# A change to a kernel

A Trainium2 kernel in Tile for eight cores. Each change is traced through the code before it is run; then its result is given, and at the end why.

## The inputs

From the reference program:

~~~python
D_MODEL = 1024
BATCH = 1
SEQ = 1024
DEPTH = 1
HEAD_DIM = 64
RWKV_HEADS = 16
RWKV_DIM = RWKV_HEADS * HEAD_DIM
DECAY_LORA = 64
AAA_LORA = 64
GATE_LORA = 160
GN_EPS = HEAD_DIM * 1e-5
RWKV_IN = 3 * RWKV_DIM + DECAY_LORA + AAA_LORA + GATE_LORA
DIL_GROUPS = ((128, 1), (512, 4), (2048, 16))
HEADS_PER_GROUP = 4
ATTN_HEADS = 3 * HEADS_PER_GROUP
ATTN_DIM = ATTN_HEADS * HEAD_DIM
ATTN_OUT_DIM = HEADS_PER_GROUP * HEAD_DIM
IN_SPLITS = (RWKV_DIM, RWKV_DIM, RWKV_DIM, DECAY_LORA, AAA_LORA, GATE_LORA,
             ATTN_DIM, ATTN_DIM, ATTN_DIM, D_MODEL, D_MODEL)
N_IN = RWKV_IN + 3 * ATTN_DIM + 2 * D_MODEL
MEM_LEN = 256
XATTN_HEADS = 4
XATTN_HEAD_DIM = D_MODEL // XATTN_HEADS
FFN_DIM = 4 * D_MODEL
NORM_EPS = 1e-6
kernel_name = 'hybrid_rwkv7_dilated_alibi_gated'
~~~

## The kernel

This version passes the check below. Parts that the changes do not touch are left out, as marked.

~~~python
import math
import numpy as np
import ml_dtypes
import concourse.bass as bass
from concourse import mybir
ALL = ("core_a", "core_b", "hbm")
BF = mybir.dt.bfloat16
F32 = mybir.dt.float32
F16 = mybir.dt.float16
A = mybir.AluOpType
AF = mybir.ActivationFunctionType
AX = mybir.AxisListType
ds = bass.ds
NEG = -1.0e30
CDEC = math.exp(-0.5)
# ... lines 16 to 21 left out
def _consts():
    I = np.eye(128, dtype=np.float32)
    i = np.arange(128)
    same = (i[:, None] // 64) == (i[None, :] // 64)
    j64 = np.arange(64)
    r = (i % 64)[:, None]
    MX = (j64[None, :] < r).astype(np.float32)
    MXT = (j64[None, :] > r).astype(np.float32)
    Minc = (j64[None, :] >= r).astype(np.float32)
    I64 = (j64[None, :] == r).astype(np.float32)
# ... lines 32 to 50 left out
def kernel(tc, ins, outs):
    nc = tc.nc
    pe, dve, act, pool_e, sp = nc.tensor, nc.vector, nc.scalar, nc.gpsimd, nc.sync
    G8 = [list(range(8))]
    pid = sp.partition_id()
    hj = pid // 2
    pid_g = pool_e.partition_id()
    par_g = pid_g % 2
    cdram = nc.inline_tensor(_consts(), name="ktab_consts")
    bdram = nc.inline_tensor(_bias(), name="ktab_bias")
    w_in = ins["w_in"]
    const_cm = tc.sbuf_pool(name="const", bufs=1)
    const = const_cm.__enter__()
    wp_cm = tc.sbuf_pool(name="wpost", bufs=1)
    wp = wp_cm.__enter__()
    psum_cm = tc.psum_pool(name="psum", bufs=8)
    psum = psum_cm.__enter__()
    early_cm = tc.sbuf_pool(name="early", bufs=1)
    early = early_cm.__enter__()
    fill_cm = tc.sbuf_pool(name="fill", bufs=1)
    fill = fill_cm.__enter__()
    sta_cm = tc.sbuf_pool(name="sta", bufs=1)
    sta = sta_cm.__enter__()
    cnt = [0]
    def T(pool, shape, dt=BF, tag=None, bufs=None):
        cnt[0] += 1
        nm = "t%d" % cnt[0]
        kw = {}
        if tag is not None:
            kw["tag"] = tag
        if bufs is not None:
            kw["bufs"] = bufs
        return pool.tile(shape, dt, name=nm, **kw)
    def ps(shape=(128, 512), dt=F32):
        return T(psum, list(shape), dt, tag="ps", bufs=6)
    def psf(shape=(128, 512), dt=F32):
        return T(psum, list(shape), dt, tag="pf", bufs=2)
# ... lines 88 to 130 stand in the diff
    g2b = T(fill, [128, 128])
    for w_ in (w2p, a2p, g2b):
# ... lines 133 to 138 stand in the diff
    wat1 = T(fill, [128, 8, 64])
# ... lines 140 to 145 stand in the diff
                     ins["xa_wkv"][0, :, ds(pid * 128 + 1024 * q, 128)].rearrange("(k p) c -> p k c", p=128))
    wg = []
    for q in range(4):
        w_ = T(wp, [128, 8, 512], tag="wr", bufs=8)
        sp.dma_start(w_[:], wslice(5664 + 512 * q, 512))
# ... lines 151 to 160 stand in the diff
        else:
            dve.tensor_tensor_reduce(junk[:], src, src, 1.0, 0.0, A.mult, A.add, ss)
# ... lines 163 to 179 stand in the diff
            for k in range(4):
                pe.transpose(p_[:, k, :], xs[:, 512 * h4 + 128 * k:512 * h4 + 128 * k + 128], idn if idn is not None else id16[:])
            d_ = dst(h4)
            if h4 == 0:
                dve.tensor_tensor(d_, p_[:], gcol[0][:, 0:4].unsqueeze(2).to_broadcast([128, 4, 128]), A.mult)
            else:
                for k in range(4):
                    act.activation(d_[:, k, :], p_[:, k, :], AF.Copy, scale=gcol[1][:, 4 + k:5 + k])
    def sumsq2(src, ss):
        jk = T(const, [128, 512], tag="junk", bufs=2)
        act.activation(jk[:], src[:, 0:512], AF.Square, accum_out=ss[:, 0:1])
# ... lines 191 to 235 stand in the diff
    omu = T(const, [128, 6], F32)
    dve.tensor_scalar(omu[:], mu6, -1.0, 1.0, A.mult, A.add)
    hw0 = T(const, [128, 1], F32)
    ha0 = T(const, [128, 1], F32)
# ... lines 240 to 260 stand in the diff
            p_ = ps()
            for k in range(8):
                r_ = nTk(k, 4 * hh, 4) if ntok == 1024 else nTp[:, k, :]
# ... lines 264 to 404 stand in the diff
    def copy_out(dst, src):
        flip[0] ^= 1
        if flip[0]:
            act.activation(dst, src, AF.Copy)
# ... lines 409 to 435 stand in the diff
    kva = T(const, [128, 8, 512], F16)
    yA = T(const, [128, 8, 64])
    yT = T(const, [128, 8, 128], F16)
    pool_e.memzero(yA[64:128])
    py_t = []
    def v1proj():
        pv1 = psf([128, 8, 64])
        for t in range(8):
            for k in range(8):
                pe.matmul(pv1[:, t, :], lhsT=nTk(k, t, 1)[:, 0, :], rhs=wat1[:, k, :], start=(k == 0), stop=(k == 7))
        act.activation(v1[:], pv1[:], AF.Copy)
    def v23proj():
        pv2 = psf([128, 4, 128])
        for t in range(4):
            for k in range(8):
                pe.matmul(pv2[:, t, :], lhsT=nTp[:, k, 128 * t:128 * t + 128], rhs=wat8[:, k, 384:512], start=(k == 0), stop=(k == 7))
        act.activation(v23[:], pv2[:], AF.Copy)
    def glora(hh, lo2, lo1g, gsb, bon):
        h5 = slice(512 * hh, 512 * hh + 512)
        p_ = psf()
        pe.matmul(p_[:], lhsT=g2a[:], rhs=lo1g[:, h5], start=True, stop=False)
        pe.matmul(p_[:], lhsT=g2b[:], rhs=lo2[:, h5], start=False, stop=True)
        act.activation(gsb[:, h5], p_[:], AF.Copy)
        p_ = psf()
        pe.matmul(p_[:], lhsT=onesbd, rhs=rk_[:, h5], start=True, stop=True)
        dve.tensor_tensor(bon[:, h5], p_[:], pv[:, h5], A.mult)
    def kvproj():
        p_ = psf()
        for k in range(8):
            pe.matmul(p_[:, 0:256], lhsT=wkv[:, k, 0:128], rhs=mnT[:, k, :], start=(k == 0), stop=(k == 7))
        for t in range(2):
            for k in range(8):
                pe.matmul(p_[:, 256 + 128 * t:384 + 128 * t], lhsT=mnT[:, k, 128 * t:128 * t + 128], rhs=wkv[:, k, 128:256],
                          start=(k == 0), stop=(k == 7))
        act.activation(kvm[:], p_[:], AF.Copy)
        with tc.collective(replica_groups=G8, shared_outs=[kva[:]], sems=1) as cc:
            (recv,) = cc.sems
            inc = cc.remote_dma_broadcast_einops(kva[:], kvm[:], remote_sem=recv, repeat="R p f -> S p R f")
            cc.wait_inc(recv, inc, acquire=[kva[:]])
    att = {}
    def att_s(t):
# ... lines 477 to 484 left out
        S = SB([128, 1280], F32, tag="S1", bufs=1)
# ... lines 486 to 491 left out
        for gq, (q_, k_, k0, n, b0, o0) in enumerate(specs):
# ... lines 493 to 501 left out
    def att_t(t):
# ... lines 503 to 505 left out
        for b0 in range(0, nblk, 8):
            nb = min(8, nblk - b0)
            p_ = psf([128, 8, 128], BF)
            for b in range(nb):
                pe.transpose(p_[:, b, :], Pm[:, 128 * (b0 + b):128 * (b0 + b) + 128], ident)
            copy_out(PT[:, b0:b0 + nb, :], p_[:, 0:nb, :])
        att[t].append(PT)
    def att_o(t):
# ... lines 514 to 518 left out
        po = psf([128, 64])
        for b in range(nblk):
            pe.matmul(po[:], lhsT=PT[:, b, :], rhs=vs[b], start=(b == 0), stop=(b == nblk - 1))
        yo = SB([128, 64], tag="yo", bufs=2)
        dve.tensor_scalar(yo[:], po[:], sm[:], None, A.mult)
        pe.transpose(py_t[0][:, t, :], yo[:], ident)
    def g_pre():
        lo2 = E(dt=F16)
        pool_e.memzero(lo2[:])
        lo1g = E((128, 1024), F16, "lg", 1)
        shift_l(pool_e, 1, lo1g)
        shift_l(pool_e, 2, lo2, 32)
        gsb = E(dt=F16)
        bon = E(dt=F16)
        act.activation(lo1g[:], lo1g[:], AF.Tanh, scale=0.5)
        dve.tensor_scalar(lo1g[:], lo1g[:], 0.5, 0.5, A.mult, A.add)
        act.activation(lo2[0:32, :], lo2[0:32, :], AF.Tanh, scale=0.5)
        dve.tensor_scalar(lo2[0:32, :], lo2[0:32, :], 0.5, 0.5, A.mult, A.add)
        return lo2, lo1g, gsb, bon
    for lev in range(5):
        nxt = []
        for gi in range(2):
            X, XT, tt = TT[gi]
            Xn = CH("X", 4)
            cp_a(Xn[:], grp(g_(XT), g_(X), 0)[:])
            XTn = None
            if lev < 4:
                XTn = CH("XT", 4)
# ... lines 547 to 555 stand in the diff
        elif lev == 3:
            att_t(0)
            att_s(1)
        else:
            att_o(0)
            gl = g_pre()
            gsb, bon = gl[2:]
        for gi in range(2):
            Xn, XTn, tt = nxt[gi]
            ttn = CH("TT", 4)
            dve.tensor_tensor(ttn[:], grp(g_(Xn), g_(tt), 0)[:], tt[:], A.add)
            TT[gi] = [Xn, XTn, ttn]
    side = []
    for gi in range(2):
        c0 = 8 * gi
        if gi == 1:
            att_t(1)
            glora(0, *gl)
        AakT = CH("AakT", 1)
        dve.tensor_tensor(AakT[:], grp(f_(Kt), f_(At), c0)[:], bc(MXT), A.mult)
        arb = CH("arb")
        dve.tensor_tensor(arb[:], grp(f_(Bt), f_(Rt), c0)[:], bc(Minc), A.mult)
        ark = CH("ark")
        dve.tensor_tensor(ark[:], grp(f_(Kt), f_(Rt), c0)[:], bc(Minc), A.mult)
        toks = []
        for src, tg_ in ((At, "atok"), (Bt, "btok"), (Kt, "ktok"), (pv3, "vtok")):
            dt_ = F16 if tg_ == "vtok" else BF
            idn = id16[:] if tg_ == "vtok" else ident
            p_ = ps([128, 8, 64], dt_)
            for u in range(8):
                for hp in HP:
                    pe.transpose(p_[hp, u, :], src[hp, c0 + u, :], idn[hp, hp])
            d_ = CH(tg_, 1 if tg_ == "atok" else 2, dt_)
            cp_a(d_[:], p_[:])
            toks.append(d_)
        atok, btok, ktok, vtok = toks
        akv = CH("akv", 1)
        cp_a(akv[:], grp(g_(AakT), g_(vtok), 0)[:])
# ... lines 594 to 604 stand in the diff
    dve.tensor_scalar(bon[:], bon[:], c_gnb, None, A.add)
    ybf = E((128, 1024), BF, "lg", 1)
    act.preload_act_table_set("natural_log_exp_and_others")
    gst = {}
    def gn_a(q, py):
        act.activation(ybf[:, 256 * q:256 * q + 256], py[:, 4 * (q % 2):4 * (q % 2) + 4, :].rearrange("p a b -> p (a b)"), AF.Copy)
    def gn_b(q):
        gst[q] = ps([128, 2, 256])
        pe.matmul(gst[q][:, 0, :], lhsT=Cmat, rhs=ybf[:, 256 * q:256 * q + 256], start=True, stop=True)
        sq = E([128, 256], BF, "gsq", 2)
        act.activation(sq[:], gst[q][:, 0, :], AF.Square)
        gst[q, 1] = sq
    def gn_c(q):
        pc = gst[q]
        h4 = slice(256 * q, 256 * q + 256)
        pe.matmul(pc[:, 1, :], lhsT=J64, rhs=gst[q, 1][:], start=True, stop=True)
        rs = E([128, 256], F32, "grs", 2)
        act.activation(rs[:], pc[:, 1, :], AF.Ln, bias=epsg[:])
        act.activation(rs[:], rs[:], AF.Exp, scale=-0.5)
        yn = E([128, 256], F16, "gyn", 2)
        dve.tensor_tensor(yn[:], pc[:, 0, :], rs[:], A.mult)
        dve.scalar_tensor_tensor(yn[:], yn[:], c_gnw, bon[:, h4], A.mult, A.add)
        dve.tensor_tensor(yT[:, 2 * q:2 * q + 2, :], yn[:].rearrange("p (a b) -> p a b", b=128),
                          gsb[:, h4].rearrange("p (a b) -> p a b", b=128), A.mult)
    Sprev = None
    py = None
    for c in range(16):
        arb, ark, btok, ktok, vtok, gb, m0, qt = side[c // 8]
        u = c % 8
        if c < 15:
            pn = ps([128, 64])
            for hp in HP:
                pe.matmul(pn[hp], lhsT=btok[hp, u, :], rhs=gb[hp, u, :], start=True, stop=False)
                pe.matmul(pn[hp], lhsT=ktok[hp, u, :], rhs=vtok[hp, u, :], start=False, stop=(Sprev is None))
            if Sprev is not None:
                for hp in HP:
                    pe.matmul(pn[hp], lhsT=m0[hp, u, :], rhs=Sprev[hp], start=False, stop=True)
            Sn = SB([128, 64], tag="S", bufs=4)
            dve.tensor_scalar(Sn[:], pn[:], Pc[:, c:c + 1], None, A.mult)
        if c % 8 == 0:
            py = ps([128, 8, 64])
        for hp in HP:
            y_ = py[hp, u, :]
            pe.matmul(y_, lhsT=gb[hp, u, :], rhs=arb[hp, u, :], start=True, stop=False)
            pe.matmul(y_, lhsT=vtok[hp, u, :], rhs=ark[hp, u, :], start=False, stop=(Sprev is None))
            if Sprev is not None:
                pe.matmul(y_, lhsT=Sprev[hp], rhs=qt[hp, u, :], start=False, stop=True)
# ... lines 652 to 654 left out
        elif c == 1:
            att_o(1)
        elif c == 5:
            att_t(2)
        elif c == 6:
            att_s(3)
        elif c == 9:
            att_o(2)
        elif c == 11:
            att_t(3)
        elif c == 14:
            att_o(3)
        if c % 4 == 3:
            gn_a(c // 4, py)
        if c in (5, 9, 13):
            gn_b((c - 5) // 4)
        if c in (7, 11, 15):
            gn_c((c - 7) // 4)
    gn_b(3)
    gn_c(3)
    act.activation(yA[0:64], py_t[0][:].rearrange("p t (b i) -> p (t b) i", i=64), AF.Copy)
    man.__exit__(None, None, None)
    man = tc.manual_schedule(engines={mybir.EngineType.PE, mybir.EngineType.Activation})
    man.__enter__()
    yR = T(const, [128, 8, 128], F16)
    yAR = T(const, [128, 8, 64])
    with tc.collective(replica_groups=G8, shared_outs=[yAR[:], yR[:]], sems=2) as cc:
        ia = cc.remote_dma_broadcast_einops(yAR[:], yA[:], remote_sem=cc.sems[0], rearrange="R p S f -> S p R f")
        ib = cc.remote_dma_broadcast_einops(yR[:], yT[:], remote_sem=cc.sems[1], rearrange="R p S f -> S p R f")
        cc.wait_inc(cc.sems[0], ia, acquire=[yAR[:]])
        cc.wait_inc(cc.sems[1], ib, acquire=[yR[:]])
# ... lines 686 to 700 stand in the diff
        src = ins[name][0].rearrange("(k p) c -> p k c", p=128)
        for hh in range(2):
            pl = pool[hh] if pool else wp
            w_ = T(pl, [128, 4, 1024], tag="wr", bufs=8)
            if gate:
                pool_e.tensor_copy(w_[0:1, 0, 0:1], yR[0:1, 0, 0:1])
            sp.dma_start(w_[:], src[:, 4 * hh:4 * hh + 4, :])
            r.append(w_)
        return lambda k: r[k // 4][:, k % 4, :]
    pat = T(wp, [128, 4, 1024])
    pool_e.memzero(pat[64:128])
    sp.dma_start(pat[0:64], ins["p_attn"][0].rearrange("(j p) c -> p j c", p=64))
    w_pr = wmat("p_rwkv")
    w_o = wmat("w_out")
    w_q = wmat("xa_wq", gate=True)
    w_xo = wmat("xa_wo", gate=True)
    stb_cm.__exit__(None, None, None)
    fill_cm.__exit__(None, None, None)
    early_cm.__exit__(None, None, None)
    late_cm = tc.sbuf_pool(name="late", bufs=1, reuse_waits="tile")
    late = late_cm.__enter__()
    gfin = T(late, [128, 1024])
    sp.dma_start(gfin[:], ins["norm_final_g"][:].unsqueeze(0).to_broadcast([128, 1024]))
    w1 = []
    for f in range(8):
        w_ = T(late, [128, 8, 512], tag="w1", bufs=8)
        pool_e.tensor_copy(w_[0:1, 0, 0:1], yR[0:1, 0, 0:1])
        sp.dma_start(w_[:], ins["ffn_w1"][0, :, 512 * f:512 * f + 512].rearrange("(k p) c -> p k c", p=128))
        w1.append(w_)
    w2 = []
    w2src = ins["ffn_w2"][0].rearrange("(q p) c -> p q c", p=128)
    for f in range(8):
        w_ = T(wp, [128, 4, 1024], tag="wr", bufs=8)
        sp.dma_start(w_[:], w2src[:, 4 * f:4 * f + 4, :])
        w2.append(w_)
    merged = T(late, [128, 1024], F16, tag="act1", bufs=2)
    for hh in range(2):
        h5 = slice(512 * hh, 512 * hh + 512)
        pb = ps()
        for j in range(4):
            pe.matmul(pb[:], lhsT=atT[:, j, :], rhs=pat[:, j, h5],
# ... lines 742 to 751 left out
        p_ = ps([128, 8, 128], F16)
# ... lines 753 to 757 left out
        for hh in range(2):
# ... lines 759 to 763 left out
    def norm_T(h, gcol):
        ss = T(const, [128, 2], F32, tag="ss", bufs=4)
        sumsq2(h[:], ss)
        rstd_of(ss[:, 0:1], ss[:, 0:1])
        xs = T(late, [128, 1024], F16, tag="act1", bufs=2)
# ... lines 769 to 776 left out
    for hh, p_ in enumerate(tokmat(mT, w_o, 8)):
        h5 = slice(512 * hh, 512 * hh + 512)
# ... lines 779 to 782 left out
        p_ = ps([128, 4, 128])
# ... lines 784 to 792 left out
        p_ = ps([128, 2, 256])
# ... lines 794 to 808 left out
        p_ = ps([128, 4, 128])
# ... lines 810 to 816 left out
    for hh, p_ in enumerate(tokmat(oT, w_xo, 8)):
        h5 = slice(512 * hh, 512 * hh + 512)
        dve.tensor_tensor(h2[:, h5], p_[:], h1[:, h5], A.add)
    hb = T(late, [128, 1024], tag="act1", bufs=2)
    for hh in range(2):
        h5 = slice(512 * hh, 512 * hh + 512)
# ... lines 823 to 830 left out
    for f in range(8):
        p_ = ps([128, 4, 128])
# ... lines 833 to 835 left out
        r_ = T(late, [128, 4, 128], tag="relu", bufs=2)
# ... lines 837 to 840 left out
        for hh in range(2):
            pe.matmul(pf[hh][:], lhsT=uT[:, f, :], rhs=w2[f // 4][:, f % 4, 512 * hh:512 * hh + 512], start=(f == 0), stop=(f == 31))
    h3 = T(late, [128, 1024], F32, tag="h", bufs=2)
    for hh in range(2):
        h5 = slice(512 * hh, 512 * hh + 512)
# ... lines 846 to 849 left out
    of = T(late, [128, 1024])
    ev = [T(late, [128, 8, 512], tag="w1", bufs=8) for _ in range(2)]
    for hh in range(2):
        h5 = slice(512 * hh, 512 * hh + 512)
        dve.scalar_tensor_tensor(of[:, h5], h3[:, h5], ssf[:, 0:1], gfin[:, h5], A.mult, A.mult)
    with tc.collective(replica_groups=G8, shared_outs=[ev[0][:], ev[1][:]], sems=2) as cc:
        incs = [cc.remote_dma_broadcast_einops(ev[q][:], of[:, 512 * q:512 * q + 512], remote_sem=cc.sems[q], repeat="R p f -> S p R f") for q in range(2)]
        for q in range(2):
            cc.wait_inc(cc.sems[q], incs[q], acquire=[ev[q][:]])
    for hh in range(2):
# ... lines 860 to 864 left out
~~~

## The check

Each version is built for the chip and then run in the instruction-level simulator with its race detector on. The run must end, and the outputs must be finite and agree with the reference within bounds. A version can fail by a data race, a semaphore race, a deadlock, NaN or inf, wrong values, a read of memory that it has not written, or a refusal by the build. The simulator fills memory that was never written with NaN and refuses most reads of bytes that still belong to an earlier tile. Tile gives a tile its slot at its first write; tiles of one tag take their slots in the order in which the code first writes them, while other ready work may be reordered; a deadlock over slots is found when the kernel is built. The race detector takes semaphore waits and drains, with what follows from them, as order. Queue order serves between TensorE's matmuls and transposes, except in the row-tile case below; on another engine it does not order a compute instruction's write after an earlier compute instruction's read, whatever the distance. It also counts as data races, when nothing orders them, two engines on one PSUM bank and 32-partition quadrant, reads included; two matmuls from different row tiles of one tiling mode into one bank and quadrant; and two Pool instructions in which different Q7 cores both read or both write the same 16 partitions, the cores being counted from each operand's start partition. A wait on an engine's compute instruction covers its earlier compute instructions. Most reads of SBUF or PSUM bytes last written under another tensor's name are refused, padding included.

## Change 1, to the kernel above

~~~diff
--- before.py
+++ after.py
@@ -88,43 +88,46 @@
     def wslice(c0, n):
         return w_in[0, :, c0].rearrange("(k p) c -> p k c", p=128) if not isinstance(c0, int) else \
             w_in[0, :, c0:c0 + n].rearrange("(k p) c -> p k c", p=128)
-    x_my = T(const, [128, 1024])
-    sp.dma_start(x_my[:], ins["x"][0, ds(pid * 128, 128), :])
+    def E(shape=(128, 1024), dt=BF, tag=None, bufs=None):
+        return T(early, list(shape), dt, tag=tag, bufs=bufs)
+    def E2(shape=(128, 1024), dt=BF):
+        return T(sta, list(shape), dt, tag="e2", bufs=10)
+    def SA(shape, dt=BF, tag=None, bufs=None):
+        return T(sta, list(shape), dt, tag=tag, bufs=bufs)
+    xt = [E2() for _ in range(8)]
+    def load_x(r):
+        sp.dma_start(xt[r][:], ins["x"][0, 128 * r:128 * r + 128, :])
+    load_x(0)
+    load_x(1)
     cst = T(const, [128, 768])
     act.dma_start(cst[:], cdram[:, :])
     ident = cst[:, 0:128]
     MX, MXT, Minc, I64 = (cst[:, 128 + 64 * q:192 + 64 * q] for q in range(4))
     onesbd, J64, Cmat = (cst[:, 384 + 128 * q:512 + 128 * q] for q in range(3))
-    id16 = T(const, [128, 128], F16)
-    dve.tensor_copy(id16[:], ident)
     rowa = T(const, [8, 128])
     act.dma_start(rowa[:], ins["norm_mix_g"][0, :].rearrange("(k p) -> k p", p=128))
-    rows = T(const, [45, 128])
-    pool_e.memzero(rows[:])
-    pcola = ps([128, 8], BF)
-    pe.transpose(pcola[:], rowa[:], ident[0:8, 0:8])
-    cola = T(const, [128, 8], F32)
-    act.activation(cola[:], pcola[:], AF.Copy)
-    colba = T(const, [128, 8])
-    dve.tensor_copy(colba[:], pcola[:])
+    load_x(2)
+    load_x(3)
     wlora = T(wp, [128, 8, 288], tag="wr", bufs=8)
     sp.dma_start(wlora[:], wslice(3072, 288))
     wrkv = T(wp, [128, 8, 384], tag="wr", bufs=8)
-    for q in (1, 0, 2):
+    def load_rkv(q):
         sp.dma_start(wrkv[:, :, 128 * q:128 * q + 128], wslice(ds(pid * 128 + 1024 * q, 128), 128))
-    for q, n in enumerate(("norm_mix_g", "norm_x_g", "norm_mem_g", "norm_ffn_g")):
-        sp.dma_start(rows[8 * q:8 * q + 8, :], ins[n][0, :].rearrange("(k p) -> k p", p=128))
-    for q, n in enumerate(("w0", "a0", "k_k", "k_a", "gn_w", "gn_b")):
-        sp.dma_start(rows[32 + q:33 + q, :], ins[n][:, :])
-    sp.dma_start(rows[38:39, :], ins["r_k"][0, :, :].rearrange("h d -> (h d)").unsqueeze(0))
-    nTh = [T(wp, [128, 8, 4, 128], F16, tag="wr", bufs=8) for _ in range(2)]
+    for r in (4, 5):
+        load_x(r)
+    load_rkv(1)
+    for r in (6, 7):
+        load_x(r)
+    rows = T(const, [45, 128])
+    pool_e.memzero(rows[:])
     mu = ins["shift_mu"]
     for q in range(3):
         sp.dma_start(rows[39 + q:40 + q, :], mu[:, ds(pid * 128 + 1024 * q, 128)])
     sp.dma_start(rows[42:44, :], mu[0, 3072:3328].rearrange("(a b) -> a b", b=128))
     sp.dma_start(rows[44:45, 0:32], mu[:, 3328:3360])
-    memt = T(fill, [128, 2, 1024], tag="mb", bufs=1)
-    sp.dma_start(memt[:], ins["mem"][0].rearrange("(t p) d -> p t d", p=128))
+    for q, n in enumerate(("w0", "a0", "k_k", "k_a", "gn_w", "gn_b")):
+        sp.dma_start(rows[32 + q:33 + q, :], ins[n][:, :])
+    sp.dma_start(rows[38:39, :], ins["r_k"][0, :, :].rearrange("h d -> (h d)").unsqueeze(0))
     w2p = T(fill, [128, 128])
     a2p = T(fill, [128, 128])
     g2a = T(fill, [128, 128])
@@ -133,6 +136,11 @@
         pool_e.memzero(w_[:])
     sp.dma_start(w2p[0:64, :], ins["w2"][0])
     sp.dma_start(a2p[64:128, :], ins["a2"][0])
+    load_rkv(0)
+    load_rkv(2)
+    for q, n in enumerate(("norm_mix_g", "norm_x_g", "norm_mem_g", "norm_ffn_g")):
+        sp.dma_start(rows[8 * q:8 * q + 8, :], ins[n][0, :].rearrange("(k p) -> k p", p=128))
+    nTh = [T(wp, [128, 4, 8, 128], F16, tag="wr", bufs=8) for _ in range(2)]
     sp.dma_start(g2a[:], ins["g2"][0, 0:128, :])
     sp.dma_start(g2b[0:32, :], ins["g2"][0, 128:160, :])
     wat8 = T(wp, [128, 8, 512], tag="wr", bufs=8)
@@ -140,6 +148,10 @@
     Q0, K0, V0 = 3360, 3360 + 768, 3360 + 1536
     for slot, (base, g) in enumerate(((Q0, 0), (Q0, 1), (K0, 2), (K0, 1), (K0, 0), (Q0, 2), (V0, 1), (V0, 2), (V0, 0))):
         sp.dma_start(wat8[:, :, 64 * slot:64 * slot + 64] if slot < 8 else wat1[:], wslice(ds(hj * 64 + base + 256 * g, 64), 64))
+    memt = T(fill, [128, 2, 1024])
+    sp.dma_start(memt[:], ins["mem"][0].rearrange("(t p) d -> p t d", p=128))
+    biasT = T(fill, [128, 1280], F32)
+    sp.dma_start(biasT[:], bdram[ds(pid, 1), :, :].rearrange("a p c -> (a p) c"))
     wkv = T(fill, [128, 8, 256])
     for q in range(2):
         sp.dma_start(wkv[:, :, 128 * q:128 * q + 128],
@@ -151,10 +163,17 @@
         wg.append(w_)
         if q == 1:
             nTp = T(wp, [128, 8, 512], F16, tag="wr", bufs=8)
-    biasT = T(fill, [128, 1280], F32, tag="mb", bufs=1)
-    sp.dma_start(biasT[:], bdram[ds(pid, 1), :, :].rearrange("a p c -> (a p) c"))
-    act.preload_act_table_set("natural_log_exp_and_others")
-    g_mix = (colba, cola)
+    x_my = T(const, [128, 1024])
+    sp.dma_start(x_my[:], ins["x"][0, ds(pid * 128, 128), :])
+    act.preload_act_table_set("exp_and_others")
+    def col(v, dt=F32, n=1):
+        c = T(const, [128, n], dt)
+        dve.memset(c[:], v)
+        return c
+    epsc, epsg, onec, mhalf = col(1e-6), col(64 * 1e-5), col(1.0), col(-0.5)
+    lnc = col(8.0 * math.log(2.0))
+    id16 = T(const, [128, 128], F16)
+    pid4 = pid_g % 4
     def sumsq(src, ss, eng, junk):
         if eng == "act":
             act.activation(junk[:], src, AF.Square, accum_out=ss)
@@ -163,17 +182,9 @@
     def rstd_of(ss, out, n=1024.0, eps=1e-6):
         act.activation(out, ss, AF.Ln, scale=1.0 / n, bias=epsc[:])
         act.activation(out, out, AF.Exp, scale=-0.5)
-    epsc = T(const, [128, 1], F32)
-    dve.memset(epsc[:], 1e-6)
-    epsg = T(const, [128, 1], F32)
-    dve.memset(epsg[:], 64 * 1e-5)
-    onec = T(const, [128, 1], F32)
-    mhalf = T(const, [128, 1], F32)
-    dve.memset(mhalf[:], -0.5)
-    dve.memset(onec[:], 1.0)
-    lnc = T(const, [128, 1], F32)
-    dve.memset(lnc[:], 8.0 * math.log(2.0))
-    junk = T(const, [128, 1024], tag="junk", bufs=2)
+    def pool_rstd(ss, n):
+        pool_e.tensor_scalar(ss, ss, 1.0 / 1024, 1e-6, A.mult, A.add)
+        pool_e.tensor_tensor(ss, ss, mhalf[:].to_broadcast([128, n]), A.pow)
     def to_T(xs, dst, gcol, ps=ps, idn=None, dt=F16):
         for h4 in range(2):
             p_ = ps([128, 4, 128], dt)
@@ -191,45 +202,86 @@
         jk2 = T(const, [128, 512], tag="junk", bufs=2)
         dve.tensor_tensor_reduce(jk2[:], src[:, 512:1024], src[:, 512:1024], 1.0, 0.0, A.mult, A.add, ss[:, 1:2])
         dve.tensor_tensor(ss[:, 0:1], ss[:, 0:1], ss[:, 1:2], A.add)
-    ssx = T(const, [128, 2], F32, tag="ss", bufs=4)
-    sumsq2(x_my[:], ssx)
-    rstd_of(ssx[:, 0:1], ssx[:, 0:1])
-    xsm = T(fill, [128, 1024], F16, tag="xs", bufs=1)
-    dve.tensor_scalar(xsm[:], x_my[:], ssx[:, 0:1], None, A.mult)
-    nm = [T(const, [128, 4, 128], F16) for _ in range(2)]
-    to_T(xsm, lambda h4: nm[h4][:], g_mix)
-    def gather(dst, src):
-        with tc.collective(replica_groups=G8, shared_outs=[dst], sems=1) as cc:
-            (recv,) = cc.sems
-            inc = cc.remote_dma_broadcast_einops(dst, src, remote_sem=recv, repeat="R p f -> S p R f")
-            cc.wait_inc(recv, inc, acquire=[dst])
-    def nmk(k):
-        return nm[k // 4][:, k % 4, :]
     def nTk(k, r0, nr):
-        return nTh[k // 4][:, r0:r0 + nr, k % 4, :]
-    lr = T(const, [128, 384], F16)
+        return nTh[r0 // 4][:, r0 % 4:r0 % 4 + nr, k, :]
+    lr = T(const, [128, 256], F16)
     pool_e.memzero(lr[:])
-    lrA = T(early, [128, 8, 384], F16)
-    flat = [(nTh[q][:].rearrange("p r k t -> p r (k t)"), nm[q][:].rearrange("p k t -> p (k t)")) for q in range(2)] + [(lrA[:], lr[:])]
-    with tc.collective(replica_groups=G8, shared_outs=[nTh[0][:], nTh[1][:], lrA[:]], sems=3) as cc:
-        def send(q):
-            return cc.remote_dma_broadcast_einops(flat[q][0], flat[q][1], remote_sem=cc.sems[q], repeat="R p f -> S p R f")
-        incs = [send(0), send(1)]
+    qz = [E([128, 512], F16) for _ in range(3)]
+    for q in range(3):
+        pool_e.memzero(qz[q][:])
+    rmask = SA([128, 512])
+    dve.memset(rmask[:], 1.0)
+    dve.memset(rmask[:, 0:512:64], 0.0)
+    P = SA([128, 16, 66])
+    dve.memset(P[:, :, 0:2], 1.0)
+    man = tc.manual_schedule(engines={mybir.EngineType.PE, mybir.EngineType.Activation, mybir.EngineType.DVE, mybir.EngineType.Pool})
+    man.__enter__()
+    ss8 = T(const, [128, 8], F32)
+    xs8 = {}
+    def sq_pair(p):
+        sumsq(xt[2 * p][:], ss8[:, 2 * p:2 * p + 1], "act", T(const, [128, 1024], tag="junk", bufs=2))
+        sumsq(xt[2 * p + 1][:], ss8[:, 2 * p + 1:2 * p + 2], "dve", T(const, [128, 1024], tag="junk", bufs=2))
+        pool_rstd(ss8[:, 2 * p:2 * p + 2], 2)
+    def scale_pair(p):
+        for r in (2 * p, 2 * p + 1):
+            xs8[r] = SA([128, 1024], F16, "xs", 3)
+        pool_e.tensor_scalar(xs8[2 * p][:], xt[2 * p][:], ss8[:, 2 * p:2 * p + 1], 1.0, A.mult, A.mult)
+        dve.tensor_scalar(xs8[2 * p + 1][:], xt[2 * p + 1][:], ss8[:, 2 * p + 1:2 * p + 2], None, A.mult)
+    def tr_pair(p):
+        for r in (2 * p + 1, 2 * p):
+            p_ = psf([128, 8, 128], F16)
+            for k in range(8):
+                pe.transpose(p_[:, k, :], xs8[r][:, 128 * k:128 * k + 128], id16[:])
+            if r % 2:
+                dve.tensor_tensor(nTh[r // 4][:, r % 4], p_[:], colba[:].unsqueeze(2).to_broadcast([128, 8, 128]), A.mult)
+            else:
+                for k in range(8):
+                    act.activation(nTh[r // 4][:, r % 4, k, :], p_[:, k, :], AF.Copy, scale=cola[:, k:k + 1])
+    def acc(w, c0, n, hh):
         p_ = ps()
-        for b, n in ((0, 128), (1, 128), (2, 32)):
-            for k in range(8):
-                pe.matmul(p_[0:n, 128 * b:128 * b + 128], lhsT=wlora[:, k, 128 * b:128 * b + n], rhs=nmk(k), start=(k == 0), stop=(k == 7))
-        act.activation(lr[:, 0:256], p_[:, 0:256], AF.Copy)
-        act.activation(lr[0:32, 256:384], p_[0:32, 256:384], AF.Copy)
-        incs.append(send(2))
-        for q, t_ in enumerate((nTh[0], nTh[1], lrA)):
-            cc.wait_inc(cc.sems[q], incs[q], acquire=[t_[:]])
-    pcol = ps([128, 45], BF)
+        for k in range(8):
+            pe.matmul(p_[0:n, :], lhsT=w[:, k, c0:c0 + n], rhs=nTk(k, 4 * hh, 4), start=(k == 0), stop=(k == 7))
+        return p_
+    def shift(p_, hh, q, out, prev):
+        m = mu6[:, q:q + 1]
+        r_ = SA([128, 512], F32, "shr", 2)
+        act.activation(r_[:], p_[:], AF.Copy, scale=omu[:, q:q + 1])
+        o = 512 * hh
+        if hh == 0:
+            dve.tensor_copy(out[:, 0:1], r_[:, 0:1])
+        else:
+            dve.scalar_tensor_tensor(out[:, 512:513], prev[:, 511:512], m, r_[:, 0:1], A.mult, A.add)
+        dve.scalar_tensor_tensor(out[:, o + 1:o + 512], p_[:, 0:511], m, r_[:, 1:512], A.mult, A.add)
+    dve.tensor_copy(id16[:], ident)
+    pcola = ps([128, 8], BF)
+    pe.transpose(pcola[:], rowa[:], ident[0:8, 0:8])
+    wu = ps()
+    for q in range(10):
+        pe.matmul(wu[:], lhsT=ident, rhs=cst[:, 0:512], start=True, stop=True)
+    cola = T(const, [128, 8], F32)
+    colba = T(const, [128, 8])
+    sq_pair(0)
+    act.activation(cola[:], pcola[:], AF.Copy)
+    dve.tensor_copy(colba[:], cola[:])
+    sq_pair(1)
+    scale_pair(0)
+    tr_pair(0)
+    scale_pair(1)
+    sq_pair(2)
+    tr_pair(1)
+    l_, k_, r_p, v_ = [None, None], [None, None], [None, None], [None, None]
+    scale_pair(2)
+    sq_pair(3)
+    l_[0] = acc(wlora, 0, 128, 0)
+    tr_pair(2)
+    scale_pair(3)
+    k_[0] = acc(wrkv, 128, 128, 0)
+    tr_pair(3)
+    pcol = psf([128, 45], BF)
     pe.transpose(pcol[:], rows[:], ident[0:45, 0:45])
     cols = T(const, [128, 45], F32)
     dve.tensor_copy(cols[:], pcol[:])
     colb = T(const, [128, 32])
-    dve.tensor_copy(colb[:], pcol[:, 0:32])
     _, g_x, g_mem, g_ffn = ((colb[:, 8 * q:8 * q + 8], cols[:, 8 * q:8 * q + 8]) for q in range(4))
     c_w0, c_a0, c_kk, c_ka, c_gnw, c_gnb, c_rk = (cols[:, 32 + q:33 + q] for q in range(7))
     mu6 = cols[:, 39:45]
@@ -240,21 +292,134 @@
     nkk = T(const, [128, 1], F32)
     hka = T(const, [128, 1], F32)
     ohka = T(const, [128, 1], F32)
-    dve.tensor_scalar(hw0[:], c_w0, 0.5, None, A.mult)
-    dve.tensor_scalar(ha0[:], c_a0, 0.5, None, A.mult)
-    dve.tensor_scalar(nkk[:], c_kk, -1.0, None, A.mult)
-    dve.tensor_scalar(hka[:], c_ka, 0.5, None, A.mult)
-    dve.tensor_scalar(ohka[:], c_ka, -0.5, 1.0, A.mult, A.add)
-    mnT = T(fill, [128, 8, 256], F16)
-    ssm = T(const, [128, 2], F32, tag="ss", bufs=4)
-    for t in range(2):
-        jk = T(const, [128, 1024], tag="junk", bufs=2)
-        sumsq(memt[:, t, :], ssm[:, t:t + 1], "act", jk)
-    rstd_of(ssm[:], ssm[:])
-    for t in range(2):
-        xs = T(fill, [128, 1024], F16, tag="xs", bufs=1)
-        dve.tensor_scalar(xs[:], memt[:, t, :], ssm[:, t:t + 1], None, A.mult)
-        to_T(xs, lambda h4: mnT[:, 4 * h4:4 * h4 + 4, 128 * t:128 * t + 128], g_mem)
+    pool_e.tensor_scalar(hw0[:], c_w0, 0.5, 1.0, A.mult, A.mult)
+    pool_e.tensor_scalar(ha0[:], c_a0, 0.5, 1.0, A.mult, A.mult)
+    pool_e.tensor_scalar(nkk[:], c_kk, -1.0, 1.0, A.mult, A.mult)
+    pool_e.tensor_scalar(hka[:], c_ka, 0.5, 1.0, A.mult, A.mult)
+    pool_e.tensor_scalar(ohka[:], c_ka, -0.5, 1.0, A.mult, A.add)
+    pool_e.tensor_copy(colb[:], cols[:, 0:32])
+    H5 = (slice(0, 512), slice(512, 1024))
+    lo1 = E2(dt=F16)
+    ta = E2(dt=F16)
+    pk = E2(dt=F16)
+    kkn = E2()
+    sq = E2()
+    mx = [E2([128, 512], F32) for _ in range(2)]
+    rinv = E2()
+    kf = E2(dt=F16)
+    Pinv = E2([128, 16, 64])
+    s_ = SA([128, 1024], F16)
+    cum = SA([128, 1024], F32)
+    cum3 = cum[:].rearrange("p (c i) -> p c i", i=64)
+    Pc = E([128, 16], F32)
+    At, Bt, Kt, Rt = (E([128, 16, 64]) for _ in range(4))
+    pv = E(dt=F16)
+    rk_ = E(dt=F16)
+    def c3(t_, hh):
+        return t_[:, H5[hh]].rearrange("p (c i) -> p c i", i=64)
+    def lo(hh):
+        shift(l_[hh], hh, 3, lo1, l_[0])
+        act.activation(lo1[0:64, H5[hh]], lo1[0:64, H5[hh]], AF.Tanh)
+    def kk(hh):
+        shift(k_[hh], hh, 1, pk, k_[0])
+        dve.tensor_scalar(kkn[:, H5[hh]], pk[:, H5[hh]], nkk[:], None, A.mult)
+        act.activation(sq[:, H5[hh]], kkn[:, H5[hh]], AF.Square)
+    def up(hh):
+        for w_, d_, b_ in ((w2p, s_, hw0), (a2p, ta, ha0)):
+            p_ = psf()
+            pe.matmul(p_[:], lhsT=w_[:], rhs=lo1[:, H5[hh]], start=True, stop=True)
+            act.activation(d_[:, H5[hh]], p_[:], AF.Tanh, scale=0.5, bias=b_[:])
+        pool_e.tensor_scalar(s_[:, H5[hh]], s_[:, H5[hh]], 1.0, 1.0, A.mult, A.add)
+        pool_e.tensor_scalar(kf[:, H5[hh]], ta[:, H5[hh]], hka[:], ohka[:], A.mult, A.add)
+        pool_e.tensor_scalar(ta[:, H5[hh]], ta[:, H5[hh]], -0.5, -0.5, A.mult, A.add)
+    def cumP(hh):
+        c8 = slice(8 * hh, 8 * hh + 8)
+        dve.tensor_tensor_scan(cum[:, H5[hh]], rmask[:], s_[:, H5[hh]], 0.0, A.mult, A.add)
+        act.activation(P[:, c8, 2:66], cum3[:, c8], AF.Exp, scale=-0.5 * CDEC)
+        act.activation(Pinv[:, c8], cum3[:, c8], AF.Exp, scale=0.5 * CDEC)
+        act.activation(Pc[:, c8], cum3[:, c8, 63:64].rearrange("p c i -> p (c i)"), AF.Exp, scale=-0.5 * CDEC)
+    def onesq(hh):
+        p_ = psf()
+        pe.matmul(p_[:], lhsT=onesbd, rhs=sq[:, H5[hh]], start=True, stop=True)
+        dve.tensor_scalar(mx[hh][:], p_[:], 1e-24, None, A.max)
+    def norm_k(hh):
+        act.activation(mx[hh][:], mx[hh][:], AF.Ln, scale=65536.0)
+        act.activation(rinv[:, H5[hh]], mx[hh][:], AF.Exp, scale=-0.5, bias=lnc[:])
+        c8 = slice(8 * hh, 8 * hh + 8)
+        dve.tensor_tensor(kkn[:, H5[hh]], kkn[:, H5[hh]], rinv[:, H5[hh]], A.mult)
+        dve.tensor_tensor(At[:, c8], c3(kkn, hh), P[:, c8, 1:65], A.mult)
+        dve.tensor_tensor(ta[:, H5[hh]], ta[:, H5[hh]], kkn[:, H5[hh]], A.mult)
+        dve.tensor_tensor(Bt[:, c8], c3(ta, hh), Pinv[:, c8], A.mult)
+    def kp(hh):
+        c8 = slice(8 * hh, 8 * hh + 8)
+        pool_e.tensor_tensor(kf[:, H5[hh]], kf[:, H5[hh]], pk[:, H5[hh]], A.mult)
+        pool_e.tensor_tensor(Kt[:, c8], c3(kf, hh), Pinv[:, c8], A.mult)
+    lo(0)
+    kk(0)
+    l_[1] = acc(wlora, 0, 128, 1)
+    up(0)
+    lo(1)
+    k_[1] = acc(wrkv, 128, 128, 1)
+    cumP(0)
+    onesq(0)
+    up(1)
+    act.preload_act_table_set("natural_log_exp_and_others")
+    kk(1)
+    norm_k(0)
+    r_p[0] = acc(wrkv, 0, 128, 0)
+    onesq(1)
+    cumP(1)
+    norm_k(1)
+    r_p[1] = acc(wrkv, 0, 128, 1)
+    kp(0)
+    kp(1)
+    pr = E2(dt=F16)
+    def rr(hh):
+        shift(r_p[hh], hh, 0, pr, r_p[0])
+        c8 = slice(8 * hh, 8 * hh + 8)
+        pool_e.tensor_tensor(Rt[:, c8], c3(pr, hh), P[:, c8, 2:66], A.mult)
+    nm = T(const, [128, 8, 128], F16)
+    def nmk(k):
+        return nm[:, k, :]
+    HP = (slice(0, 64), slice(64, 128))
+    def grp(lhs, rhs, c0):
+        p_ = ps([128, 8, 64])
+        for u in range(8):
+            for hp in HP:
+                pe.matmul(p_[hp, u, :], lhsT=lhs(c0 + u, u)[hp], rhs=rhs(c0 + u, u)[hp], start=True, stop=True)
+        return p_
+    def bc(m):
+        return m.unsqueeze(1).to_broadcast([128, 8, 64])
+    f_ = lambda t_: (lambda c, u: t_[:, c, :])
+    g_ = lambda t_: (lambda c, u: t_[:, u, :])
+    TT = []
+    def mkX(gi):
+        c0 = 8 * gi
+        XT = E([128, 8, 64], BF, "XT0", 2)
+        X = E([128, 8, 64], BF, "X0", 2)
+        dve.tensor_tensor(XT[:], grp(f_(Bt), f_(At), c0)[:], bc(MXT), A.mult)
+        dve.tensor_tensor(X[:], grp(f_(At), f_(Bt), c0)[:], bc(MX), A.mult)
+        tt = E([128, 8, 64], BF, "TT0", 2)
+        dve.tensor_tensor(tt[:], XT[:], bc(I64), A.add)
+        TT.append([X, XT, tt])
+    mkX(0)
+    rr(0)
+    v_[0] = acc(wrkv, 256, 128, 0)
+    shift(v_[0], 0, 2, pv, v_[0])
+    mkX(1)
+    rr(1)
+    v_[1] = acc(wrkv, 256, 128, 1)
+    shift(v_[1], 1, 2, pv, v_[0])
+    for k in range(8):
+        pool_e.tensor_copy(nTp[:, k, :].rearrange("p (h r a) -> p h r a", h=2, r=4)[:, 0].unsqueeze(3), nTh[0][:, :, k, :].rearrange("p r (a two) -> p r a two", two=2)[:, :, :, ds(par_g, 1)])
+        pool_e.tensor_copy(nTp[:, k, :].rearrange("p (h r a) -> p h r a", h=2, r=4)[:, 1].unsqueeze(3), nTh[1][:, :, k, :].rearrange("p r (a two) -> p r a two", two=2)[:, :, :, ds(par_g, 1)])
+    man.__exit__(None, None, None)
+    man = tc.manual_schedule(engines={mybir.EngineType.PE})
+    man.__enter__()
+    lrA = T(early, [128, 8, 256], F16)
+    k32 = E([128, 512], F16)
+    k1 = E(dt=F16)
+    q3a = T(fill, [64, 1024], F16)
     def proj(w, c0, n, ntok=1024, ps=ps):
         out = []
         for hh in range(ntok // 512):
@@ -264,141 +429,66 @@
                 pe.matmul(p_[0:n, :], lhsT=w[:, k, c0:c0 + n], rhs=r_, start=(k == 0), stop=(k == 7))
             out.append(p_)
         return out
+    def attproj(part):
+        if part == 0:
+            (pA,) = proj(wat8, 0, 128, 512, psf)
+            act.activation(qz[0][0:64, :], pA[0:64, :], AF.Copy, scale=0.125)
+            act.activation(qz[1][64:128, :], pA[64:128, :], AF.Copy, scale=0.125)
+        elif part == 1:
+            (pD,) = proj(wat8, 128, 128, 512, psf)
+            act.activation(k32[:], pD[:], AF.Copy)
+        else:
+            pE = proj(wat8, 256, 128, 1024, psf)
+            for hh in range(2):
+                act.activation(k1[:, 512 * hh:512 * hh + 512], pE[hh][:], AF.Copy)
+                dve.tensor_scalar(q3a[:, 512 * hh:512 * hh + 512], pE[hh][64:128, :], 0.125, None, A.mult)
+            pool_e.tensor_copy(qz[2][0:64, :].unsqueeze(2), q3a[:].rearrange("p (a two) -> p a two", two=2)[:, :, ds(par_g, 1)])
+    def rk_side():
+        pool_e.tensor_scalar(rk_[:], pr[:], c_rk, 1.0, A.mult, A.mult)
+        pool_e.tensor_tensor(rk_[:], rk_[:], kf[:], A.mult)
+    def own():
+        for q in range(2):
+            with tc.If(pid_g // 4 == q):
+                pool_e.tensor_copy(nm[:].unsqueeze(1), nTh[q][:, ds(pid4, 1)])
+    def lora_g():
+        p_ = psf()
+        for b, n in ((0, 128), (1, 32)):
+            for k in range(8):
+                pe.matmul(p_[0:n, 128 * b:128 * b + 128], lhsT=wlora[:, k, 128 + 128 * b:128 + 128 * b + n], rhs=nmk(k), start=(k == 0), stop=(k == 7))
+        act.activation(lr[:, 0:128], p_[:, 0:128], AF.Copy)
+        act.activation(lr[0:32, 128:256], p_[0:32, 128:256], AF.Copy)
+        with tc.collective(replica_groups=G8, shared_outs=[lrA[:]], sems=1) as cc:
+            inc = cc.remote_dma_broadcast_einops(lrA[:], lr[:], remote_sem=cc.sems[0], repeat="R p f -> S p R f")
+            cc.wait_inc(cc.sems[0], inc, acquire=[lrA[:]])
     def shift_l(eng, q, out, n=128):
-        src = lrA[0:n, :, 128 * q:128 * q + 128]
+        src = lrA[0:n, :, 128 * (q - 1):128 * (q - 1) + 128]
         m = mu6[0:n, 3 + q:4 + q]
         o3 = out[0:n, :].rearrange("p (r t) -> p r t", t=128)
-        eng.tensor_scalar(o3, src, omu[0:n, 3 + q:4 + q], None, A.mult)
+        eng.tensor_scalar(o3, src, omu[0:n, 3 + q:4 + q], 1.0, A.mult, A.mult)
         dve.scalar_tensor_tensor(o3[:, :, 1:128], src[:, :, 0:127], m, o3[:, :, 1:128], A.mult, A.add)
         dve.scalar_tensor_tensor(o3[:, 1:8, 0:1], src[:, 0:7, 127:128], m, o3[:, 1:8, 0:1], A.mult, A.add)
-    def shift(pp, q, out, n=128):
-        m = mu6[0:n, q:q + 1]
-        for hh in range(2):
-            r_ = T(sta, [128, 512], F32, tag="shr", bufs=2)
-            act.activation(r_[0:n, :], pp[hh][0:n, :], AF.Copy, scale=omu[0:n, q:q + 1])
-            o = 512 * hh
-            if hh == 0:
-                dve.tensor_copy(out[0:n, 0:1], r_[0:n, 0:1])
-            else:
-                dve.scalar_tensor_tensor(out[0:n, 512:513], pp[0][0:n, 511:512], m, r_[0:n, 0:1], A.mult, A.add)
-            dve.scalar_tensor_tensor(out[0:n, o + 1:o + 512], pp[hh][0:n, 0:511], m, r_[0:n, 1:512], A.mult, A.add)
-    def E(shape=(128, 1024), dt=BF, tag=None, bufs=None):
-        return T(early, list(shape), dt, tag=tag, bufs=bufs)
-    def E2(shape=(128, 1024), dt=BF):
-        return T(sta, list(shape), dt, tag="e2", bufs=9)
-    def SA(shape, dt=BF, tag=None, bufs=None):
-        return T(sta, list(shape), dt, tag=tag, bufs=bufs)
-    rmask = SA([128, 1024])
-    dve.memset(rmask[:], 1.0)
-    dve.memset(rmask[:, 0:1024:64], 0.0)
-    for k in range(8):
-        pool_e.tensor_copy(nTp[:, k, :].rearrange("p (r a) -> p r a", r=8).unsqueeze(3), nTh[k // 4][:, :, k % 4, :].rearrange("p r (a two) -> p r a two", two=2)[:, :, :, ds(par_g, 1)])
-    man = tc.manual_schedule(engines={mybir.EngineType.PE, mybir.EngineType.Activation, mybir.EngineType.DVE})
-    man.__enter__()
-    pkrv = {q: [ps(), ps()] for q in (1, 0, 2)}
-    def krv(q, k0):
-        for hh in range(2):
-            for k in range(k0, k0 + 4):
-                pe.matmul(pkrv[q][hh][:], lhsT=wrkv[:, k, 128 * q:128 * q + 128], rhs=nTk(k, 4 * hh, 4), start=(k == 0), stop=(k == 7))
-    wu = psf()
-    for q in range(12):
-        pe.matmul(wu[:], lhsT=nmk(0), rhs=cst[:, 0:512], start=True, stop=True)
-    for q in (1, 0, 2):
-        krv(q, 0)
-    lo1 = E2(dt=F16)
-    shift_l(dve, 0, lo1)
-    act.activation(lo1[0:64, :], lo1[0:64, :], AF.Tanh)
-    s_ = SA([128, 1024], F16)
-    ta = E2(dt=F16)
-    for hh in range(2):
-        h5 = slice(512 * hh, 512 * hh + 512)
-        for w_, d_, b_ in ((w2p, s_, hw0), (a2p, ta, ha0)):
-            p_ = psf()
-            pe.matmul(p_[:], lhsT=w_[:], rhs=lo1[:, h5], start=True, stop=True)
-            act.activation(d_[:, h5], p_[:], AF.Tanh, scale=0.5, bias=b_[:])
-        if hh == 0:
-            krv(1, 4)
-    pk = E2(dt=F16)
-    shift(pkrv[1], 1, pk)
-    kkn = E2()
-    dve.tensor_scalar(kkn[:], pk[:], nkk[:], None, A.mult)
-    sq = E2()
-    act.activation(sq[:], kkn[:], AF.Square)
-    krv(0, 4)
-    rinv = E2()
-    mxs = []
-    act.preload_act_table_set("natural_log_exp_and_others")
-    dve.tensor_scalar(s_[:], s_[:], 1.0, None, A.add)
-    for hh in range(2):
-        p_ = psf()
-        pe.matmul(p_[:], lhsT=onesbd, rhs=sq[:, 512 * hh:512 * hh + 512], start=True, stop=True)
-        mxs.append((p_, E2([128, 512], F32)))
-    krv(2, 4)
-    cum = SA([128, 1024], F32)
-    dve.tensor_tensor_scan(cum[:], rmask[:], s_[:], 0.0, A.mult, A.add)
-    P = SA([128, 16, 66])
-    cum3 = cum[:].rearrange("p (c i) -> p c i", i=64)
-    dve.memset(P[:, :, 0:2], 1.0)
-    for p_, mx in mxs:
-        dve.tensor_scalar(mx[:], p_[:], 1e-24, None, A.max)
-    act.activation(P[:, :, 2:66], cum3, AF.Exp, scale=-0.5 * CDEC)
-    for p_, mx in mxs:
-        act.activation(mx[:], mx[:], AF.Ln, scale=65536.0)
-    for hh in range(2):
-        act.activation(rinv[:, 512 * hh:512 * hh + 512], mxs[hh][1][:], AF.Exp, scale=-0.5, bias=lnc[:])
-    dve.tensor_tensor(kkn[:], kkn[:], rinv[:], A.mult)
-    Pinv = E2([128, 16, 64])
-    act.activation(Pinv[:], cum3, AF.Exp, scale=0.5 * CDEC)
-    Pc = E([128, 16], F32)
-    act.activation(Pc[:], cum3[:, :, 63:64].rearrange("p c i -> p (c i)"), AF.Exp, scale=-0.5 * CDEC)
-    def c3(t_):
-        return t_[:].rearrange("p (c i) -> p c i", i=64)
-    nga = E2(dt=F16)
-    act.activation(nga[:], ta[:], AF.Identity, scale=-0.5, bias=mhalf[:])
-    kf = E2(dt=F16)
-    act.activation(kf[:], ta[:], AF.Identity, scale=hka[:], bias=ohka[:])
-    dve.tensor_tensor(nga[:], nga[:], kkn[:], A.mult)
-    At = E([128, 16, 64])
-    dve.tensor_tensor(At[:], c3(kkn), P[:, :, 1:65], A.mult)
-    Bt = E([128, 16, 64])
-    dve.tensor_tensor(Bt[:], c3(nga), Pinv[:], A.mult)
-    dve.tensor_tensor(kf[:], kf[:], pk[:], A.mult)
-    Kt = E([128, 16, 64])
-    dve.tensor_tensor(Kt[:], c3(kf), Pinv[:], A.mult)
-    pr = E2(dt=F16)
-    shift(pkrv[0], 0, pr)
-    Rt = E([128, 16, 64])
-    dve.tensor_tensor(Rt[:], c3(pr), P[:, :, 2:66], A.mult)
-    pv = E(dt=F16)
-    shift(pkrv[2], 2, pv)
-    rk_ = E(dt=F16)
-    pool_e.tensor_scalar(rk_[:], pr[:], c_rk, None, A.mult)
-    pool_e.tensor_tensor(rk_[:], rk_[:], kf[:], A.mult)
-    qz = [E([128, 512], F16) for _ in range(3)]
-    for q in range(3):
-        pool_e.memzero(qz[q][:])
-    k32 = E([128, 512], F16)
-    k1 = E(dt=F16)
-    q3a = T(fill, [64, 1024], F16)
-    (pA,) = proj(wat8, 0, 128, 512, psf)
-    act.activation(qz[0][0:64, :], pA[0:64, :], AF.Copy, scale=0.125)
-    act.activation(qz[1][64:128, :], pA[64:128, :], AF.Copy, scale=0.125)
-    (pD,) = proj(wat8, 128, 128, 512, psf)
-    act.activation(k32[:], pD[:], AF.Copy)
+    def mem_norm():
+        for t in range(2):
+            jk = T(const, [128, 1024], tag="junk", bufs=2)
+            sumsq(memt[:, t, :], ssm[:, t:t + 1], "act", jk)
+        pool_rstd(ssm[:], 2)
+    def mem_T(t):
+        xs = T(fill, [128, 1024], F16, tag="xs", bufs=1)
+        pool_e.tensor_scalar(xs[:], memt[:, t, :], ssm[:, t:t + 1], 1.0, A.mult, A.mult)
+        to_T(xs, lambda h4: mnT[:, 4 * h4:4 * h4 + 4, 128 * t:128 * t + 128], g_mem, psf)
+    mnT = T(fill, [128, 8, 256], F16)
+    ssm = T(const, [128, 2], F32, tag="ss", bufs=4)
+    rk_side()
+    attproj(0)
+    attproj(1)
+    attproj(2)
+    own()
+    lora_g()
     sta_cm.__exit__(None, None, None)
     stb_cm = tc.sbuf_pool(name="stb", bufs=1, reuse_waits="tile")
     stb = stb_cm.__enter__()
     def SB(shape, dt=BF, tag=None, bufs=None):
         return T(stb, list(shape), dt, tag=tag, bufs=bufs)
-    HP = (slice(0, 64), slice(64, 128))
-    def grp(lhs, rhs, c0):
-        p_ = ps([128, 8, 64])
-        for u in range(8):
-            for hp in HP:
-                pe.matmul(p_[hp, u, :], lhsT=lhs(c0 + u, u)[hp], rhs=rhs(c0 + u, u)[hp], start=True, stop=True)
-        return p_
-    def bc(m):
-        return m.unsqueeze(1).to_broadcast([128, 8, 64])
     def cp_a(dst, src):
         act.activation(dst, src, AF.Copy)
     flip = [0]
@@ -409,27 +499,8 @@
         else:
             dve.tensor_copy(dst, src)
     pv3 = pv[:].rearrange("p (c i) -> p c i", i=64)
-    f_ = lambda t_: (lambda c, u: t_[:, c, :])
-    g_ = lambda t_: (lambda c, u: t_[:, u, :])
     CH = lambda tag, bufs=2, dt=BF: SB([128, 8, 64], dt, tag=tag, bufs=bufs)
-    TT = []
-    for gi in range(2):
-        c0 = 8 * gi
-        XT = CH("XT", 4)
-        X = CH("X", 4)
-        dve.tensor_tensor(XT[:], grp(f_(Bt), f_(At), c0)[:], bc(MXT), A.mult)
-        dve.tensor_tensor(X[:], grp(f_(At), f_(Bt), c0)[:], bc(MX), A.mult)
-        tt = CH("TT", 4)
-        dve.tensor_tensor(tt[:], XT[:], bc(I64), A.add)
-        TT.append([X, XT, tt])
-    pE = proj(wat8, 256, 128, 1024, psf)
-    for hh in range(2):
-        act.activation(k1[:, 512 * hh:512 * hh + 512], pE[hh][:], AF.Copy)
-        dve.tensor_scalar(q3a[:, 512 * hh:512 * hh + 512], pE[hh][64:128, :], 0.125, None, A.mult)
-    pool_e.tensor_copy(qz[2][0:64, :].unsqueeze(2), q3a[:].rearrange("p (a two) -> p a two", two=2)[:, :, ds(par_g, 1)])
-    man.__exit__(None, None, None)
-    man = tc.manual_schedule(engines={mybir.EngineType.PE})
-    man.__enter__()
+    pv3 = pv[:].rearrange("p (c i) -> p c i", i=64)
     v1 = E([128, 8, 64])
     v23 = E([128, 4, 128])
     kvm = T(const, [128, 512], F16)
@@ -547,9 +618,12 @@
                 copy_out(XTn[:], grp(g_(X), g_(XT), 0)[:])
             nxt.append((Xn, XTn, tt))
         if lev == 0:
+            mem_norm()
             v1proj()
+            mem_T(0)
         elif lev == 1:
             v23proj()
+            mem_T(1)
             att_s(0)
         elif lev == 2:
             kvproj()
@@ -594,11 +668,11 @@
         tt = TT[gi][2]
         w_ = CH("Wb", 1)
         cp_a(w_[:], grp(g_(tt), g_(atok), 0)[:])
-        gb = CH("Gb")
+        gb = E([128, 8, 64], BF, "TT0", 2)
         cp_a(gb[:], grp(g_(tt), g_(akv), 0)[:])
-        m0 = CH("M0T")
+        m0 = E([128, 8, 64], BF, "XT0", 2)
         dve.tensor_tensor(m0[:], grp(g_(w_), g_(btok), 0)[:], bc(I64), A.add)
-        qt = CH("QT")
+        qt = E([128, 8, 64], BF, "X0", 2)
         dve.tensor_tensor(qt[:], grp(g_(w_), g_(arb), 0)[:], Rt[:, c0:c0 + 8, :], A.add)
         side.append((arb, ark, btok, ktok, vtok, gb, m0, qt))
     glora(1, *gl)
@@ -686,15 +760,15 @@
     atT = T(const, [128, 4, 128])
     dve.tensor_copy(atT[:].rearrange("p j (i r) -> p j i r", r=2), yAR[:].rearrange("p (j r) i -> p j i r", r=2))
     tg = T(const, [128, 4, 512], F16)
-    for q in range(4):
+    for q in (0, 2, 1, 3):
         p_ = psf()
         for k in range(8):
             pe.matmul(p_[:], lhsT=nmk(k), rhs=wg[q][:, k, :], start=(k == 0), stop=(k == 7))
         e_ = T(const, [128, 512], F32, tag="junk", bufs=2)
         act.activation(e_[:], p_[:], AF.Exp, scale=-1.0)
-        dve.tensor_scalar(e_[:], e_[:], 1.0, None, A.add)
-        with nc.allow_low_precision(reason="gate value in [0, 1], kept in f16"):
-            dve.reciprocal(tg[:, q, :], e_[:])
+        dve.tensor_scalar(e_[:], e_[:], 1e30, None, A.min)
+        act.activation(e_[:], e_[:], AF.Ln, bias=onec[:])
+        act.activation(tg[:, q, :], e_[:], AF.Exp, scale=-1.0)
     man.__exit__(None, None, None)
     def wmat(name, pool=None, gate=False):
         r = []
~~~

### Trace

1. Hunks in order.
 - x is loaded as eight `xt` tiles (pool sta, tag "e2", bufs 9 to 10). Loads are re-ordered, `nTh` becomes [128,4,8,128] (tag "wr"), and memt and biasT get their own slots.
 - `x_my` moves down, the table preload changes, and the `col` constants and `pool_rstd` appear.
 - The gather of nTh goes; each core now normalises all eight row tiles under manual order on PE, ACT, DVE and Pool. `lr`/`lrA` shrink to 256 columns.
 - shift/kk/up/cumP/norm run per half. `mkX` uses early tags XT0, X0, TT0.
 - `own()` copies nm under `tc.If`, `lora_g` broadcasts lrA, and mem_norm/mem_T move into the level loop.
 - gb, m0, qt take tags TT0, XT0, X0. The gate uses Ln/Exp.

2. Loads and "e2". `xt` takes 8 of 10 slots. Later first writes run lo1, pk, kkn, sq, ta, kf, Pinv, mx0, rinv, mx1, pr. lo1 and pk take slots 9 and 10. kkn needs a released xt, and all xt readers (`sq_pair`, `scale_pair`) stand before `lo(0)`. pr is the eleventh after xt; lo1 was last read in `up(1)`, ahead of `rr(0)`. This tag closes with pr in `rr(0)`.

3. xs, bufs 3. `scale_pair(0)` fills two, and `scale_pair(1)` takes the third plus one freed by `tr_pair(0)`, which precedes it. Pairs 2 and 3 follow `tr_pair(1)` and `tr_pair(2)`. No cycle there.

4. PSUM "ps", 6 slots: pcola, wu, l0, k0, l1, k1. r0 and r1 reuse those of pcola and wu. `mkX(0)` needs two more: l0 is freed by `lo(1)` and k0 by `kk(1)`, both earlier on ACT and DVE. "pf": each `tr_pair` writes two [128,8,128] F16 tiles, 2048 B each, one bank apiece, and evacuates both. This holds.

5. Tag "wr", bufs 8, across the moved lines. Which tiles carry it before the late weights? wlora, wrkv, nTh[0], nTh[1], wat8, wg0 to wg3, nTp: ten tiles for eight slots. Slots go at first write, in the code's order of first writes:
 - wlora, `sp.dma_start(wlora[:], ...)`: slot 1.
 - wrkv, `load_rkv(1)`: slot 2.
 - wat8, the slot loop: slot 3.
 - wg0, wg1, wg2, wg3, `sp.dma_start(w_[:], wslice(5664 + 512 * q, 512))`: slots 4 to 7.
 - nTh[0], in `tr_pair(0)` at r=1: slot 8.
 - nTh[1], in `tr_pair(2)` at r=5: ninth, needing a release.
 - nTp, in the Pool copies: tenth.
 The positions of `nTh = [T(...)]` and `nTp = T(...)` among the loads do not reserve a slot, as neither line writes.

6. Can any of the eight be released before nTh[1] is first written? Each holder's last reader:
 - wlora: `l_[1] = acc(wlora, 0, 128, 1)` reads `nTk(k, 4, 4)`, which is nTh[1]; `lora_g` reads it still later.
 - wrkv: `k_[1] = acc(wrkv, 128, 128, 1)` and others read nTh[1].
 - wat8: `attproj` reads nTp, whose second half is copied from `nTh[1]`; v23proj reads wat8 too.
 - wg0 to wg3: the gate loop near the end, after `nmk`, which `own()` fills.
 - nTh[0]: read by `acc(..., 0)`, by nTp's copies, by `attproj(2)`, by `own()`, and by v1proj through `nTk(k, t, 1)` for t = 0 to 3.
 Every release therefore stands behind the write of nTh[1]. Moreover PE is under manual order, so the later matmuls cannot be pulled ahead.

7. How did the earlier code escape with the same ten tiles? There the readers of wlora were the matmuls with `rhs=nmk(k)`, from the core's own nm, not from nTh. They needed neither gather and could run as ready work, freeing wlora for nTh[1]; wrkv's `krv` matmuls then freed a slot for nTp. The change removed that independence: wlora is now multiplied by `nTk`. The count that was met by early release is no longer met.

8. Could wg2 and wg3 yield their slots to nTh? Tiles of one tag are first written in code order, and the wg loop precedes `tr_pair`. Nothing gates those DMAs, so they hold slots 6 and 7. The cycle stands: nTh[1]'s write waits on a release, and each release waits on a reader that needs nTh[1].

9. Remaining places, briefly. SBUF at sta, from the printed tiles: const about 32320, wp 73728, early about 43072, fill 23552, sta 40000 (20480+6144+1024+2112+4096+2048+4096), in all 212672 B against about 208 KiB. It fits only by a small margin; tiles in the left-out lines could change that, and they are not guessed at.

10. Values. `kf = ta*hka + ohka` is read before ta is rescaled, on the same Pool sequence. The rmask scan resets every 64 columns, so half-scans with seed 0.0 agree with the full one. `P[:, c8, 1:65]` for half 1 follows `cumP(1)`. The gate is exp(-ln(1+e)), a sigmoid. lrA's columns start at `128 * (q - 1)`, matching lr's two blocks. All agree.

11. Names and reuse. gb takes TT0's slots after level 0 last read tt, and m0 and qt likewise for XT0 and X0. `own()` writes nm in one of two branches for each core, so `nmk` reads written bytes. The Trainium skill does not say whether Pool has `pow`; that remains a small doubt. Pool operands are all SBUF, which accords with the Trainium skill's PSUM page, where GpSimd has no PSUM access.

12. Weighing. The "wr" tag holds seven DMA-filled tiles plus nTh[0], and nTh[1] can get no slot on any schedule. That is met while building, ahead of any run. The space margin is second, and Pool's pow third. The forecast is a slot deadlock found by the build.

Verdict before the run: it deadlocks (chance of passing: 13 in 100).

### Result

The version deadlocked.

~~~text
concourse.bass_interp.DeadlockException: Deadlock detected!
Tile t19_170 (needed by I-356, InstTensorTensor from kernel.py::236) is waiting for a slot of tag 'wr' of pool 'wpost' (bufs=8); all of that tag's slots are held by t11_132, t12_134, t18_169, t20_173, t25_191, t26_193, t28_196, t29_198.
Tile t178_1103 (needed by I-1104, InstTensorScalarPtr from kernel.py::477) is waiting for a slot of tag 'xs' of pool 'fill' (bufs=1); all of that tag's slots are held by t162_938.
If the tiles on a line above must be live at the same time, raise bufs= for their tag or give some of them another tag.
Core 0, ins I-367, InstActivation from kernel.py::239 deadlocked waiting for instruction I-366, InstActivation from kernel.py::239 to start in instruction I-367
Core 0, ins I-368, InstActivation from kernel.py::239 deadlocked waiting for instruction I-366, InstActivation from kernel.py::239 to start in instruction I-368
Core 0, ins I-370, InstActivation from kernel.py::239 deadlocked waiting for instruction I-369, InstA
~~~

## Trying a fix

Steps 5 to 8 found this fault: t19 is nTh[1], and the holders on its 'wr' line are wlora t11, wrkv t12, nTh[0] t18, wat8 t20 and wg0 to wg3 t25, t26, t28, t29. The t178 line, mem_T(1)'s xs behind mem_T(0)'s t162, follows from the blocked PE order.

~~~diff
--- before.py
+++ after.py
@@ -158,5 +158,5 @@
                      ins["xa_wkv"][0, :, ds(pid * 128 + 1024 * q, 128)].rearrange("(k p) c -> p k c", p=128))
     wg = []
-    for q in range(4):
+    for q in range(2):
         w_ = T(wp, [128, 8, 512], tag="wr", bufs=8)
         sp.dma_start(w_[:], wslice(5664 + 512 * q, 512))
@@ -485,4 +485,8 @@
     own()
     lora_g()
+    for q in (2, 3):
+        w_ = T(wp, [128, 8, 512], tag="wr", bufs=8)
+        sp.dma_start(w_[:], wslice(5664 + 512 * q, 512))
+        wg.append(w_)
     sta_cm.__exit__(None, None, None)
     stb_cm = tc.sbuf_pool(name="stb", bufs=1, reuse_waits="tile")
~~~

The first writes now run wlora, wrkv, wat8, wg0, wg1, nTh[0], nTh[1], nTp: eight tiles for eight slots. wg2 and wg3 then wait only for wrkv and wlora, whose readers all stand earlier. Four slots are still left for w_pr and w_o. No space is added, but Pool's pow and the write of nm under tc.If are untested and may hide a second fault. Chance of passing: 72 in 100.

The patched version passed the check.

The run confirms that eight slots serve the ten tiles once `wg[2]` and `wg[3]` load late, and it answers the forecast's doubts for this check; it was not made on a chip. The patch cures the fault. It gives up the early loads of both tiles. By the count, moving `wg[3]` alone would do, as `nTp` could take wrkv's slot after `v_[1]`; no run tested that.

## Why change 1 failed

The rule, from the stated check, is that a tile takes its slot at its first write, in code order within its tag, so each tile beyond `bufs` needs a holder whose readers do not depend on it. Before the change wlora was multiplied by `nmk(k)`, the core's own tile. Its readers needed no gathered tile, and its slot could go to `nTh[1]`.

On a chip. The build stops while the instructions are being ordered, so no program exists and nothing reaches a chip.

The trace in hindsight. The forecast of a slot deadlock was right, and steps 5 to 8 decided it. The space sum of step 9 recounts to 212672 B against about 208 KiB, but it rested on left-out lines, and step 11 left `A.pow` on Pool open. The patched version keeps both the same tiles and the `pow`, so both doubts close for this check. The trace did not foresee the "xs" line; the patched version leaves that tag alone and passes, so that wait was a consequence of the first.

To carry over. When a change makes early readers of one tile of a shared tag depend on a later tile of that tag, list the tag's first writes in code order and ask for each tile beyond `bufs` which holder can be released before its first write. A `tile()` call placed early reserves no slot.
